# Tensor-engine wait before the last-chunk transposes in the second block's neighbourhood attention, final pass

A Trainium2 kernel in raw Bass, reviewed for correctness before it was run.

## The reference

~~~python
import math
import jax, jax.numpy as jnp
from jax import lax
import numpy as np
D_MODEL = 1024
BATCH = 1
SEQ = 1024
DEPTH = 1
MIX_WIDTH = D_MODEL
ATT_WIDTH = MIX_WIDTH // 2
POOL_WIDTH = MIX_WIDTH - ATT_WIDTH
HEAD_DIM = 64
N_Q_HEADS = ATT_WIDTH // HEAD_DIM
N_KV_HEADS = 2
Q_PER_KV = N_Q_HEADS // N_KV_HEADS
KV_WIDTH = N_KV_HEADS * HEAD_DIM
Q_BLOCK = 128
GRID_W = 64
AXIS_ROPE_DIM = HEAD_DIM // 2
ROPE_THETA = 10000.0
POOL_WINDOWS = (2, 4, 8, 16)
N_POOL_GROUPS = len(POOL_WINDOWS)
POOL_GROUP_DIM = POOL_WIDTH // N_POOL_GROUPS
IN_PROJ_WIDTH = ATT_WIDTH + 2 * KV_WIDTH + POOL_WIDTH
D_FF = 2816
CONV_W = 3
N_MOD = 6
EPS = 1e-6
def rmsnorm(x, g):
    xf = x.astype(jnp.float32)
    y = xf * lax.rsqrt(jnp.mean(xf * xf, axis=-1, keepdims=True) + EPS)
    return (y * g.astype(jnp.float32)).astype(x.dtype)
def axial_rope_tables(T):
    rows = T // GRID_W
    row = jnp.repeat(jnp.arange(rows), GRID_W).astype(jnp.float32)
    col = jnp.tile(jnp.arange(GRID_W), rows).astype(jnp.float32)
    inv = 1.0 / (ROPE_THETA ** (jnp.arange(0, AXIS_ROPE_DIM, 2, dtype=jnp.float32) / AXIS_ROPE_DIM))
    ang_r = row[:, None] * inv[None, :]
    ang_c = col[:, None] * inv[None, :]
    return jnp.cos(ang_r), jnp.sin(ang_r), jnp.cos(ang_c), jnp.sin(ang_c)
def rotate_chunk(u, cos, sin):
    half = AXIS_ROPE_DIM // 2
    u1, u2 = u[..., :half], u[..., half:]
    cos = cos[None, :, None, :]
    sin = sin[None, :, None, :]
    return jnp.concatenate([u1 * cos - u2 * sin, u2 * cos + u1 * sin], axis=-1)
def apply_axial_rope(u, tables):
    cr, sr, cc, sc = tables
    uf = u.astype(jnp.float32)
    out = jnp.concatenate([rotate_chunk(uf[..., :AXIS_ROPE_DIM], cr, sr),
                           rotate_chunk(uf[..., AXIS_ROPE_DIM:], cc, sc)], axis=-1)
    return out.astype(u.dtype)
def blocked_gqa(q, k, v):
    B, T = q.shape[0], q.shape[1]
    nb = T // Q_BLOCK
    q = q * jnp.asarray(1.0 / math.sqrt(HEAD_DIM), q.dtype)
    qb = q.reshape(B, nb, Q_BLOCK, N_KV_HEADS, Q_PER_KV, HEAD_DIM).transpose(1, 0, 2, 3, 4, 5)
    def one_block(qblk):
        s = jnp.einsum('bqkgd,bskd->bkgqs', qblk, k).astype(jnp.float32)
        p = jax.nn.softmax(s, axis=-1).astype(v.dtype)
        return jnp.einsum('bkgqs,bskd->bqkgd', p, v)
    o = lax.map(one_block, qb)
    return o.transpose(1, 0, 2, 3, 4, 5).reshape(B, T, N_Q_HEADS * HEAD_DIM)
def centred_mean_minus_self(u, w):
    B, T, C = u.shape
    uf = u.astype(jnp.float32)
    S = jnp.concatenate([jnp.zeros((B, 1, C), jnp.float32), jnp.cumsum(uf, axis=1)], axis=1)
    t = jnp.arange(T)
    lo = jnp.maximum(t - w // 2, 0)
    hi = jnp.minimum(t + w // 2 - 1, T - 1)
    win = S[:, hi + 1] - S[:, lo]
    cnt = (hi - lo + 1).astype(jnp.float32)[None, :, None]
    return (win / cnt - uf).astype(u.dtype)
def pool_mixer(u, w_pool, pool_scale):
    B, T, _ = u.shape
    ug = u.reshape(B, T, N_POOL_GROUPS, POOL_GROUP_DIM)
    pooled = jnp.stack([centred_mean_minus_self(ug[:, :, g], POOL_WINDOWS[g])
                        for g in range(N_POOL_GROUPS)], axis=2)
    mixed = jnp.einsum('btgc,gcd->btgd', pooled, w_pool)
    return mixed.reshape(B, T, POOL_WIDTH) * pool_scale
def conv_gated_ffn(h, w_up, conv_w, conv_b, w_down):
    u = h @ w_up
    up = jnp.pad(u, ((0, 0), (1, 1), (0, 0)))
    u = up[:, :-2] * conv_w[0] + up[:, 1:-1] * conv_w[1] + up[:, 2:] * conv_w[2] + conv_b
    gate, val = u[..., :D_FF], u[..., D_FF:]
    return (jax.nn.silu(gate) * val) @ w_down
def first_inputs(seed: int = 0) -> dict:
    key = jax.random.key(seed)
    ks = jax.random.split(key, 16)
    f32 = jnp.float32
    nrm = lambda k, shape, s: jax.random.normal(k, shape, f32) * s
    return {
        "x": nrm(ks[0], (BATCH, SEQ, D_MODEL), 1.0),
        "c": nrm(ks[1], (BATCH, D_MODEL), 1.0),
        "w_ada": nrm(ks[2], (DEPTH, D_MODEL, N_MOD * D_MODEL), 0.5 * D_MODEL ** -0.5),
        "b_ada": nrm(ks[3], (DEPTH, N_MOD * D_MODEL), 0.01),
        "norm1_g": 1.0 + nrm(ks[4], (DEPTH, D_MODEL), 0.02),
        "w_in": nrm(ks[5], (DEPTH, D_MODEL, IN_PROJ_WIDTH), D_MODEL ** -0.5),
        "q_norm_g": 1.0 + nrm(ks[6], (DEPTH, HEAD_DIM), 0.02),
        "k_norm_g": 1.0 + nrm(ks[7], (DEPTH, HEAD_DIM), 0.02),
        "w_pool": nrm(ks[8], (DEPTH, N_POOL_GROUPS, POOL_GROUP_DIM, POOL_GROUP_DIM), POOL_GROUP_DIM ** -0.5),
        "pool_scale": 1.0 + nrm(ks[9], (DEPTH, POOL_WIDTH), 0.1),
        "w_out": nrm(ks[10], (DEPTH, MIX_WIDTH, D_MODEL), MIX_WIDTH ** -0.5),
        "norm2_g": 1.0 + nrm(ks[11], (DEPTH, D_MODEL), 0.02),
        "w_up": nrm(ks[12], (DEPTH, D_MODEL, 2 * D_FF), D_MODEL ** -0.5),
        "conv_w": nrm(ks[13], (DEPTH, CONV_W, 2 * D_FF), CONV_W ** -0.5),
        "conv_b": nrm(ks[14], (DEPTH, 2 * D_FF), 0.01),
        "w_down": nrm(ks[15], (DEPTH, D_FF, D_MODEL), D_FF ** -0.5),
    }
def first_block(x, c, w_ada, b_ada, norm1_g, w_in, q_norm_g, k_norm_g, w_pool, pool_scale,
              w_out, norm2_g, w_up, conv_w, conv_b, w_down):
    B, T, D = x.shape
    tables = axial_rope_tables(T)
    c_act = jax.nn.silu(c)
    for l in range(DEPTH):
        mod = c_act @ w_ada[l] + b_ada[l]
        sh1, sc1, g1, sh2, sc2, g2 = [m[:, None, :] for m in jnp.split(mod, N_MOD, axis=-1)]
        h = rmsnorm(x, norm1_g[l]) * (1.0 + sc1) + sh1
        proj = h @ w_in[l]
        o0 = ATT_WIDTH
        o1 = o0 + KV_WIDTH
        o2 = o1 + KV_WIDTH
        q = proj[..., :o0].reshape(B, T, N_Q_HEADS, HEAD_DIM)
        k = proj[..., o0:o1].reshape(B, T, N_KV_HEADS, HEAD_DIM)
        v = proj[..., o1:o2].reshape(B, T, N_KV_HEADS, HEAD_DIM)
        u_pool = proj[..., o2:]
        q = apply_axial_rope(rmsnorm(q, q_norm_g[l]), tables)
        k = apply_axial_rope(rmsnorm(k, k_norm_g[l]), tables)
        att = blocked_gqa(q, k, v)
        pool = pool_mixer(u_pool, w_pool[l], pool_scale[l])
        mix = jnp.concatenate([att, pool], axis=-1) @ w_out[l]
        x = x + g1 * mix
        h2 = rmsnorm(x, norm2_g[l]) * (1.0 + sc2) + sh2
        x = x + g2 * conv_gated_ffn(h2, w_up[l], conv_w[l], conv_b[l], w_down[l])
    return x
CTX_LEN = 256
W_CONV = 512
W_FNO = 512
N_FGROUPS = 4
N_HEADS = 8
W_ATTN = N_HEADS * HEAD_DIM
WIN_H = 8
WIN_W = 16
Q_BLOCK_W = 16
K_BLOCK_W = 2 * WIN_W
N_BRANCH = 3
NEG_INF = -1e30
D_IN = 4 * W_CONV + 2 * W_FNO + 4 * W_ATTN + N_BRANCH * D_MODEL
KV_LO = 4 * W_CONV + 2 * W_FNO + W_ATTN
KV_HI = KV_LO + 2 * W_ATTN
def rmsnorm_2(x, g):
    xf = x.astype(jnp.float32)
    y = xf * lax.rsqrt(jnp.mean(xf * xf, axis=-1, keepdims=True) + EPS)
    return (y * g.astype(jnp.float32)).astype(x.dtype)
def split_proj(p):
    sizes = (W_CONV,) * 4 + (W_FNO,) * 2 + (W_ATTN,) * 4 + (D_MODEL,) * N_BRANCH
    points = np.cumsum(sizes)[:-1].tolist()
    return jnp.split(p, points, axis=-1)
def heads(t):
    return t.reshape(t.shape[0], t.shape[1], N_HEADS, HEAD_DIM)
def short_conv(u, w_conv, b_conv):
    up = jnp.pad(u, ((0, 0), (1, 1), (0, 0)))
    return up[:, :-2] * w_conv[0] + up[:, 1:-1] * w_conv[1] + up[:, 2:] * w_conv[2] + b_conv
def fourier_mix(u):
    b, l, w = u.shape
    ug = u.reshape(b, l, N_FGROUPS, w // N_FGROUPS).astype(jnp.float32)
    y = jnp.fft.fft2(ug, axes=(1, 3), norm='ortho').real
    return y.reshape(b, l, w).astype(u.dtype)
def context_attention(q, k, v):
    s = jnp.einsum('bqhd,bkhd->bhqk', q, k).astype(jnp.float32) * (HEAD_DIM ** -0.5)
    p = jax.nn.softmax(s, axis=-1).astype(v.dtype)
    o = jnp.einsum('bhqk,bkhd->bqhd', p, v)
    return o.reshape(o.shape[0], o.shape[1], W_ATTN)
def neighbourhood_attention(q, k, v, k_ctx, v_ctx, rpb):
    b, s, h, dh = q.shape
    rows = s // GRID_W
    kh = min(WIN_H, rows)
    n_cb = GRID_W // Q_BLOCK_W
    scale = HEAD_DIM ** -0.5
    q = q.reshape(b, rows, n_cb, Q_BLOCK_W, h, dh)
    k = k.reshape(b, rows, GRID_W, h, dh)
    v = v.reshape(b, rows, GRID_W, h, dh)
    qcol = np.arange(GRID_W).reshape(n_cb, Q_BLOCK_W)
    kcs = np.clip(np.arange(n_cb) * Q_BLOCK_W - WIN_W // 2, 0, GRID_W - K_BLOCK_W)
    kcol = kcs[:, None] + np.arange(K_BLOCK_W)[None, :]
    cs = np.clip(qcol - WIN_W // 2, 0, GRID_W - WIN_W)
    col_ok = (kcol[:, None, :] >= cs[..., None]) & (kcol[:, None, :] < cs[..., None] + WIN_W)
    dc_idx = np.clip(kcol[:, None, :] - qcol[..., None] + WIN_W - 1, 0, 2 * WIN_W - 2)
    rpb_col = rpb[:, :, dc_idx]
    mask = col_ok[:, :, None, :]
    def row_block(r):
        rs = jnp.clip(r - kh // 2, 0, rows - kh)
        qr = lax.dynamic_index_in_dim(q, r, axis=1, keepdims=False)
        kb = lax.dynamic_slice_in_dim(k, rs, kh, axis=1)[:, :, kcol]
        vb = lax.dynamic_slice_in_dim(v, rs, kh, axis=1)[:, :, kcol]
        dr_idx = rs + jnp.arange(kh) - r + (WIN_H - 1)
        bias = jnp.take(rpb_col, dr_idx, axis=1).transpose(0, 2, 3, 1, 4).astype(jnp.float32)
        s_loc = jnp.einsum('bnqhd,binchd->bhnqic', qr, kb).astype(jnp.float32) * scale + bias
        s_loc = jnp.where(mask, s_loc, NEG_INF)
        s_ctx = jnp.einsum('bnqhd,bkhd->bhnqk', qr, k_ctx).astype(jnp.float32) * scale
        n_loc = kh * K_BLOCK_W
        sc = jnp.concatenate([s_loc.reshape(b, h, n_cb, Q_BLOCK_W, n_loc), s_ctx], axis=-1)
        p = jax.nn.softmax(sc, axis=-1).astype(v.dtype)
        p_loc = p[..., :n_loc].reshape(b, h, n_cb, Q_BLOCK_W, kh, K_BLOCK_W)
        p_ctx = p[..., n_loc:]
        return (jnp.einsum('bhnqic,binchd->bnqhd', p_loc, vb)
                + jnp.einsum('bhnqk,bkhd->bnqhd', p_ctx, v_ctx))
    o = lax.map(row_block, jnp.arange(rows))
    return o.transpose(1, 0, 2, 3, 4, 5).reshape(b, s, W_ATTN)
def merge_branches(pieces, attn_o, w_conv, b_conv, w_br_a, w_br_f, w_br_c, w_out):
    a_x, a_b, a_c, a_z, f_u, f_z, _q, _k, _v, c_z, g_a, g_f, g_c = pieces
    silu, sig = jax.nn.silu, jax.nn.sigmoid
    y_a = (a_b * short_conv(a_c * a_x, w_conv, b_conv) * silu(a_z)) @ w_br_a
    y_f = (fourier_mix(f_u) * silu(f_z)) @ w_br_f
    y_c = (attn_o * silu(c_z)) @ w_br_c
    return (sig(g_a) * y_a + sig(g_f) * y_f + sig(g_c) * y_c) @ w_out
def hybrid_layer(x, ctx, c, c_ctx, norm_g, w_ada, b_ada, w_in, b_in, w_conv, b_conv,
                 rpb, w_br_a, w_br_f, w_br_c, w_out, update_ctx):
    mod_l = jax.nn.silu(c) @ w_ada + b_ada
    mod_c = jax.nn.silu(c_ctx) @ w_ada + b_ada
    sh_l, sc_l, gt_l = jnp.split(mod_l[:, None, :], 3, axis=-1)
    sh_c, sc_c, gt_c = jnp.split(mod_c, 3, axis=-1)
    h_lat = rmsnorm_2(x, norm_g) * (1.0 + sc_l) + sh_l
    h_ctx = rmsnorm_2(ctx, norm_g) * (1.0 + sc_c) + sh_c
    pl = split_proj(h_lat @ w_in + b_in)
    if update_ctx:
        pc = split_proj(h_ctx @ w_in + b_in)
        k_c, v_c = pc[7], pc[8]
    else:
        k_c, v_c = jnp.split(h_ctx @ w_in[:, KV_LO:KV_HI] + b_in[KV_LO:KV_HI], 2, axis=-1)
    k_c, v_c = heads(k_c), heads(v_c)
    o_lat = neighbourhood_attention(heads(pl[6]), heads(pl[7]), heads(pl[8]), k_c, v_c, rpb)
    x_new = x + gt_l * merge_branches(pl, o_lat, w_conv, b_conv, w_br_a, w_br_f, w_br_c, w_out)
    if update_ctx:
        o_ctx = context_attention(heads(pc[6]), k_c, v_c)
        ctx = ctx + gt_c * merge_branches(pc, o_ctx, w_conv, b_conv, w_br_a, w_br_f, w_br_c, w_out)
    return x_new, ctx
def second_inputs(seed: int = 0) -> dict:
    key = jax.random.key(seed)
    ks = jax.random.split(key, 17)
    f32 = jnp.float32
    nrm = lambda k, shape, s: jax.random.normal(k, shape, f32) * s
    return {
        'x': nrm(ks[0], (BATCH, SEQ, D_MODEL), 1.0),
        'c': nrm(ks[1], (BATCH, D_MODEL), 1.0),
        'ctx': nrm(ks[2], (BATCH, CTX_LEN, D_MODEL), 1.0),
        'c_ctx': nrm(ks[3], (D_MODEL,), 1.0),
        'norm_g': 1.0 + nrm(ks[4], (DEPTH, D_MODEL), 0.05),
        'w_ada': nrm(ks[5], (DEPTH, D_MODEL, 3 * D_MODEL), 0.5 * D_MODEL ** -0.5),
        'b_ada': nrm(ks[6], (DEPTH, 3 * D_MODEL), 0.01),
        'w_in': nrm(ks[7], (DEPTH, D_MODEL, D_IN), D_MODEL ** -0.5),
        'b_in': nrm(ks[8], (DEPTH, D_IN), 0.01),
        'w_conv': nrm(ks[9], (DEPTH, 3, W_CONV), 3 ** -0.5),
        'b_conv': nrm(ks[10], (DEPTH, W_CONV), 0.01),
        'rpb': nrm(ks[11], (DEPTH, N_HEADS, 2 * WIN_H - 1, 2 * WIN_W - 1), 0.1),
        'w_br_a': nrm(ks[12], (DEPTH, W_CONV, D_MODEL), W_CONV ** -0.5),
        'w_br_f': nrm(ks[13], (DEPTH, W_FNO, D_MODEL), W_FNO ** -0.5),
        'w_br_c': nrm(ks[14], (DEPTH, W_ATTN, D_MODEL), W_ATTN ** -0.5),
        'w_out': nrm(ks[15], (DEPTH, D_MODEL, D_MODEL), D_MODEL ** -0.5),
        'final_g': 1.0 + nrm(ks[16], (D_MODEL,), 0.05),
    }
def second_block(x, c, ctx, c_ctx, norm_g, w_ada, b_ada, w_in, b_in, w_conv, b_conv,
              rpb, w_br_a, w_br_f, w_br_c, w_out, final_g):
    for l in range(DEPTH):
        x, ctx = hybrid_layer(x, ctx, c, c_ctx, norm_g[l], w_ada[l], b_ada[l], w_in[l], b_in[l],
                              w_conv[l], b_conv[l], rpb[l], w_br_a[l], w_br_f[l], w_br_c[l],
                              w_out[l], update_ctx=(l < DEPTH - 1))
    return rmsnorm_2(x, final_g)
def setup_inputs(seed=0):
    out = dict(first_inputs(seed))
    for name, value in second_inputs(seed + 1).items():
        if name != "x":
            out[name + "_2"] = value
    return out
def reference(
    x, c, w_ada, b_ada, norm1_g, w_in, q_norm_g, k_norm_g, w_pool, pool_scale, w_out, norm2_g,
    w_up, conv_w, conv_b, w_down, c_2, ctx_2, c_ctx_2, norm_g_2, w_ada_2, b_ada_2, w_in_2,
    b_in_2, w_conv_2, b_conv_2, rpb_2, w_br_a_2, w_br_f_2, w_br_c_2, w_out_2, final_g_2,
):
    x = first_block(
        x, c, w_ada, b_ada, norm1_g, w_in, q_norm_g, k_norm_g, w_pool, pool_scale, w_out,
        norm2_g, w_up, conv_w, conv_b, w_down,
    )
    return second_block(
        x, c_2, ctx_2, c_ctx_2, norm_g_2, w_ada_2, b_ada_2, w_in_2, b_in_2, w_conv_2, b_conv_2,
        rpb_2, w_br_a_2, w_br_f_2, w_br_c_2, w_out_2, final_g_2,
    )
_drawn_inputs = setup_inputs
def setup_inputs(seed=0):
    import zlib
    import numpy as np
    out = dict(_drawn_inputs(seed))
    spreads = {}
    factors = {'b_ada': 5.099,
     'norm1_g': 8.0,
     'q_norm_g': 8.0,
     'k_norm_g': 8.0,
     'pool_scale': 2.876,
     'norm2_g': 8.0,
     'conv_b': 8.0,
     'ctx_2': 6.136,
     'c_ctx_2': 2.859,
     'norm_g_2': 3.98,
     'b_ada_2': 8.0,
     'b_in_2': 8.0,
     'b_conv_2': 64.0,
     'rpb_2': 200.0}
    for name, (base, spread) in spreads.items():
        noise = np.random.default_rng([zlib.crc32(name.encode()), seed]).standard_normal(out[name].shape)
        drawn = base * np.exp(spread * noise) if base else spread * noise
        out[name] = __import__('jax').numpy.asarray(drawn.astype(out[name].dtype))
    for name, factor in factors.items():
        out[name] = (out[name] * factor).astype(out[name].dtype)
    return out
~~~

## The kernel before

This version deadlocked:

~~~text
DeadlockException: Deadlock detected!
simulate(): machine quiescent with 25 timeline(s) still parked — deadlock:
  core 0 I-11368: parked on SemWait { wait: SyncWait { sync_type: semaphore, id: 216, ant_name: Some("pv2_done"), wait_mode: sem_ge_imm, wait_value: Some(49), wait_reg: None }, receive_overhead_ns: 7 }
  core 0 I-11370: parked on DeviceAcquire { device: Engine { engine: DVE, component: WAIT_STAGE }, role: OTHER, parts: DeviceParts { mask: 65535, mode: 0 } }
  core 0 I-11372: parked on DeviceAcquire { device: Engine { engine: DVE, component: WAIT_STAGE }, role: OTHER, parts: DeviceParts { mask: 65535, mode: 0 } }
  core 0 I-11374: parked on DeviceAcquire { device: Engine { engine: DVE, component: WAIT_STAGE }, role: OTHER, parts: DeviceParts { mask: 65535, mode: 0 } }
  core 0 I-1649: parked on SemWait { wait: SyncWait { sync_type: semaphore, id: 175, ant_name: Some("rc_ready"), wait_mode: sem_ge_imm, wait_value: Some(116), wait_reg: None }, receive_overhead_ns: 35 }
  core 0 I-1650: parked on DeviceAcquire { device: Engine { engine: Pool, component: WAIT_STAGE }, role: OTHER, parts: DeviceParts { mask: 65535, mode: 0 } }
  core 0 I-1652: parked on DeviceAcquire { device: Engine { engine: Pool, component: WAIT_STAGE }, role: OTHER, parts: DeviceParts { mask: 65535, mode: 0 } }
  core 0 I-1653: parked on DeviceAcquire { device: Engine { engine: Pool, component: WAIT_STAGE }, role: OTHER, parts: DeviceParts { mask: 65535, mode: 0 } }
[cut]
~~~

Parts that the change does not touch are left out, as marked.

~~~python
import math
from contextlib import ExitStack, contextmanager
import numpy as np
import concourse.bass as bass
from concourse import mybir
F32 = mybir.dt.float32
F32R = mybir.dt.float32r
ACT = mybir.ActivationFunctionType
ALU = mybir.AluOpType
AX = mybir.AxisListType
P = 128
D = 1024
T = 1024
KD = D // P
TT = T // P
HALF = 512
HD = 64
NQ, NKV = 8, 2
FF = 2816
FC = FF // P
GROUPS = (8, 8, 6)
POOL_W = (2, 4, 8, 16)
GRID = 64
ROWS = T // GRID
CTX = 256
KH, KW, QW = 8, 32, 16
NLOC = 12 * KW
NB = GRID // QW
EPS = 1e-6
NEG = -1e30
FEW = 16
KCS = [min(max(n * QW - 8, 0), GRID - KW) for n in range(NB)]
KIND = [0, 1, 1, 2]
SCALE = HD ** -0.5
NKEY = NLOC + CTX
NCH = 4 * NB + 2
NDFT = 2 * 4 * HALF + 2 * P + HALF
PARTS = ((0, 1, 2), (3, 4))
HALVES = (slice(0, HALF), slice(HALF, T))
# ... lines 40 to 48 left out
IN_ORDER = ("k", "v", "p0", "q0", "p1", "m0", "q1", "p2", "m1", "q2", "p3", "m2", "q3", "m3")
MIX_AT = [IN_ORDER.index(f"m{g}") for g in range(4)]
POOL_AT = [IN_ORDER.index(f"p{g}") for g in range(4)]
TURN_AT = [IN_ORDER.index(name) for name in ("k", "q0", "q1", "q2", "q3")]
MIXES, POOLS = {n: g for g, n in enumerate(MIX_AT)}, {n: g for g, n in enumerate(POOL_AT)}
TURNS = {n: m for m, n in enumerate(TURN_AT)}
ADA_LATE, ADA_FFN, PER_CHUNK = list(range(24, 40)), [*range(40, 48), *range(60, 72)], 5
ADA2_AT = {0: 3, 1: 3, 3: 3, 6: 3}
N_UP, N_DOWN = [], []
# ... lines 58 to 63 left out
N_F = N_ATT2 + 16
N_GF = N_F + 8
N_GC = N_GF + 16
N_A = N_GC + 16
N_GA = N_A + 16
N_OUT2 = N_GA + 16
_VECS = [("b_ada", 48), ("norm1_g", 8), ("pool_scale", 4), ("norm2_g", 8), ("conv_w", 132), ("conv_b", 44),
         ("b_ada_2", 24), ("norm_g_2", 8), ("b_in_2", 64), ("w_conv_2", 12), ("b_conv_2", 4), ("final_g_2", 8),
         ("q_norm_g", 1), ("k_norm_g", 1)]
VCOL, NVEC = {}, 0
# ... lines 74 to 76 left out
_CONSTS = [("ident", 128), ("headmean", 128), ("rot", 128), ("headsel", 2), ("one", 1), ("eps", 1), ("zero", 1), ("edge", 64)]
CCOL, NCONST = {}, 0
# ... lines 79 to 97 left out
def build(nc, A, out):
    ctx = ExitStack()
    with ctx:
        BASE = 16512
        def at(name, kb, shape, dt=F32):
            return nc.alloc_sbuf_tensor_at(name, shape, dt, offset=BASE + int(kb * 1024))
        def sem(name):
            return ctx.enter_context(nc.semaphore(name))
        XT = at("XT", 0, [P, KD, T])
        QN = at("QN", 0, [P, 4, T])
        KN = at("KN", 16, [P, T])
        VN = at("VN", 20, [P, T])
        ROPE1 = at("ROPE1", 24, [P, T])
        ROPE2 = at("ROPE2", 28, [P, T])
        KHI = at("KHI", 24, [P, T], F32R)
        KLO = at("KLO", 28, [P, T])
        QST = [at(f"QST{s}", 24 + 4 * s, [P, NQ, P], F32R) for s in range(2)]
        HH = at("HH", 32, [P, KD, T], F32R)
        HL = at("HL", 64, [P, KD, T], F32R)
        SQ = [at(f"SQ{s}", 64 + 4 * s, [P, T]) for s in range(2)]
        PTH = at("PTH", 32, [P, TT, 4, P], F32R)
        PTL = at("PTL", 48, [P, TT, 4, P], F32R)
        EX = [at(f"EX{s}", kb, [P, T]) for s, kb in enumerate((64, 68, 16, 20))]
        VTOK = at("VTOK", 72, [P, TT, NKV, P], F32R)
        C1B = at("C1B", 80, [P, D])
        QH = at("QH", 88, [P, 4, P], F32R)
        QL = at("QL", 90, [P, 4, P])
        OT = at("OT", 92, [P, 4, P])
        OTMP = at("OTMP", 94, [P, HALF])
        ADA1 = [at(f"ADA1{j}", 96 + 16 * j, [P, 4, D]) for j in range(4)]
        C1A = at("C1A", 188, [P, D])
        SQS = at("SQS", 72, [P, T])
# ... lines 130 to 132 left out
        MH = at("MH", 96, [P, KD, T], F32R)
        ML = at("ML", 128, [P, KD, T], F32R)
        COS = at("COS", 96, [P, T])
        SIN = at("SIN", 100, [P, T])
        PLH = at("PLH", 104, [P, T], F32R)
        PLL = at("PLL", 108, [P, T], F32R)
        PAD = 8
        UP = at("UP", 128, [P, T + 2 * PAD])
        WINS = [at("WIN0", 132.5, [P, T + 2 * PAD]), at("WIN1", 137, [P, T + 2 * PAD])]
        GH = at("GH", 96, [P, 8, T], F32R)
        GL = at("GL", 128, [P, 8, T], F32R)
        CX = at("CX", 152, [P, KD, CTX])
        SQC = at("SQC", 120, [P, KD, CTX])
        HCH = at("HCH", 120, [P, KD, CTX], F32R)
        HCL = at("HCL", 152, [P, KD, CTX], F32R)
        BIAS = [at(f"BIAS{half}", 4.5 * half, [P, 3, NLOC]) for half in range(2)]
# ... lines 149 to 158 left out
        CBF = at("CBF", 96, [P, 4, T])
        DFT = at("DFT", 0, [P, NDFT])
        VW = at("VW", 20, [P, 8, P])
        VROW = at("VROW", 24, [P, P])
        FE = at("FE", 25, [P, HALF + 1])
        FO = at("FO", 27.25, [P, HALF])
        SB = at("SB", 29.25, [P, HALF])
        ALT = at("ALT", 31.25, [P, 4])
        BRH = at("BRH", 128, [P, 4, T], F32R)
        BRL = at("BRL", 144, [P, 4, T], F32R)
        CBL = at("CBL", 96, [P, 4, T], F32R)
        CBH = at("CBH", 112, [P, 4, T], F32R)
        S = at("S", 0, [P, KD, T])
        SL = at("SL", 0, [P, KD, T], F32R)
        SH = at("SH", 96, [P, KD, T], F32R)
        XT2 = at("XT2", 32, [P, KD, T])
        WF = [at(f"WF{s}", 160 + 4 * s, [P, KD, P]) for s in range(2)]
        ADA5 = at("ADA5", 108, [P, PER_CHUNK, D])
        JUNK = at("JUNK", 144, [P, D])
# ... lines 178 to 181 left out
        WH = [at(f"WH{s}", 168 + 4 * s, [P, KD, P], F32R) for s in range(2)]
        WL = [at(f"WL{s}", 176 + 4 * s, [P, KD, P], F32R) for s in range(2)]
        EV = [at(f"EV{s}", 184 + 4 * s, [P, T]) for s in range(2)]
        CV = [at(f"CV{s}", 192 + 4 * s, [P, T]) for s in range(2)]
        XN = (CV[0], CV[1], EV[0])
        KSH = at("KSH", 184, [P, NKV, T], F32R)
        KSL = at("KSL", 192, [P, NKV, T], F32R)
        VEC = at("VEC", 200, [P, NVEC])
        CON = at("CON", 200 + 1.5625, [P, NCONST])
# ... lines 191 to 196 left out
        SD = at("SD", small + 0.59375, [P, TT])
        RS = at("RS", small + 0.625, [P, TT])
        QSD = at("QSD", small + 0.65625, [P, TT, NQ])
        RSN = at("RSN", small + 1.15625, [P, TT, NQ])
        NIL = at("NIL", small + 0.5625, [P, 1])
        RC2 = at("RC2", small + 0.5, [P, 2])
        SD2 = at("SD2", small + 0.53125, [P, 2])
        MX = at("MX", small + 1.40625, [P, 8])
        NBI = at("NBI", small + 1.4375, [P, 8])
        SUM = at("SUM", small + 1.46875, [P, 8])
        RC = at("RC", small + 1.5, [P, 8])
        DG = [at(f"DG{s}", small + 1.625 + 0.5 * s, [P, P]) for s in range(2)]
# ... lines 209 to 215 left out
        acc = ctx.enter_context(nc.psum_tensor("acc", [P, 2, T], F32))
        turn = ctx.enter_context(nc.psum_tensor("turn", [P, T], F32))
        bank6 = ctx.enter_context(nc.psum_tensor("bank6", [P, HALF], F32))
        bank7 = ctx.enter_context(nc.psum_tensor("bank7", [P, HALF], F32))
        turns = [turn[:, 0:HALF], turn[:, HALF:], bank7[:, :]]
        consts_in, x_in, rope_in = sem("consts_in"), [sem(f"x_in{k}") for k in range(KD)], sem("rope_in")
        cond_in, cond_ready = sem("cond_in"), sem("cond_ready")
# ... lines 223 to 257 left out
        c2_done, c2_read = sem("c2_done"), sem("c2_read")
        scores2_done, nb2_ready, exp2_done, exn2_ready, pt2_done, pt2_ready, pv2_done, o2_ready = (
            sem("scores2_done"), sem("nb2_ready"), sem("exp2_done"), sem("exn2_ready"), sem("pt2_done"), sem("pt2_ready"),
            sem("pv2_done"), sem("o2_ready"))
        cbh_ready, cbl_ready = sem("cbh_ready"), sem("cbl_ready")
        dft_in, fold_ready, chan_done, vw_ready, seq_done, sb_ready, y_ready, brh_ready = (
# ... lines 264 to 437 left out
        def _(pool):
# ... lines 439 to 452 left out
            def stack_queries(it, s, step, done=None):
# ... lines 454 to 457 left out
                else:
                    b = step - 1
                    steps.settle()
                    if done is not None:
                        pool.wait_ge(exn_ready, done)
                    dst = QST[s % 2][64:128, :, :].rearrange("p (i j) q -> p i j q", j=2)[:, :, b, :]
# ... lines 464 to 528 left out
        def _(pe):
            def context_gemm(context, slot, k_n=KD):
                for k in range(k_n):
                    for w, x in ((WH, HCH), (WH, HCL), (WL, HCH)):
                        mm = pe.matmul(context[:, 0:CTX], w[slot][:, k, :], x[:, k, :],
                                       start=(k == 0 and w is WH and x is HCH), stop=(k == k_n - 1 and w is WL))
                mm.then_inc(c2_done, 1)
            def first_pair(n, q, context=None):
                pe.wait_ge(w_split, n + 2)
                if n >= 2:
                    pe.wait_ge(acc_read, n)
                if context is not None:
                    context_gemm(context, 0)
                def products(k, s, w, x):
                    for c in range(2):
                        mm = pe.matmul(acc[:, s, HALF * c:HALF * c + HALF], w[s][:, k, :], x[:, k, HALF * c:HALF * c + HALF],
                                       start=(k == 0 and w is WH and x is HH), stop=(k == KD - 1 and x is HL))
                    return mm
                for k in range(KD - 1):
# ... lines 548 to 560 left out
            def halves_pair(n, q, context=None):
                pe.wait_ge(w_split, n + 1)
                pe.wait_ge(acc_read, n - 1)
                if context is not None:
                    context_gemm(context, 0)
                def products(k, s, h, w, x):
                    return pe.matmul(acc[:, s, HALVES[h]], w[s][:, k, :], x[:, k, HALVES[h]],
                                     start=(k == 0 and w is WH and x is HH), stop=(k == KD - 1 and x is HL))
                def chunk(k, h, tiles):
                    pe.wait_ge(hh_ready, chunk_base(q) + h * KD + k + 1)
# ... lines 571 to 597 left out
            def gemm_by_halves(n, slot, hi, lo, k_n, q):
                pe.wait_ge(w_split, n + 1)
                pe.wait_ge(acc_read, n - 1)
                for h in range(2):
                    for k in range(k_n):
                        for w, x in ((WH, hi), (WH, lo), (WL, hi)):
                            mm = pe.matmul(acc[:, slot, HALVES[h]], w[slot][:, k, :], x[:, k, HALVES[h]],
                                           start=(k == 0 and w is WH and x is hi), stop=(k == k_n - 1 and w is WL))
                        if k == k_n - 1:
                            mm.then_inc(half_done if h == 0 else acc_done, 1)
# ... lines 608 to 611 left out
            def gemm(n, slot, hi, lo, k_n=KD, context=None, last_chunk=None):
                pe.wait_ge(w_split, n + 1)
                if not isinstance(n, int) or n >= 2:
                    pe.wait_ge(acc_read, n - 1)
                if context is not None:
                    context_gemm(context, slot, k_n)
                for k in range(k_n):
                    if k == k_n - 1 and last_chunk is not None:
                        pe.wait_ge(post_done, last_chunk)
                    for w, x in ((WH, hi), (WH, lo), (WL, hi)):
                        for c in range(2):
                            last = pe.matmul(acc[:, slot, HALF * c:HALF * c + HALF], w[slot][:, k, :],
                                             x[:, k, HALF * c:HALF * c + HALF],
                                             start=(k == 0 and w is WH and x is hi), stop=(k == k_n - 1 and w is WL))
                last.then_inc(acc_done, 1)
            def token_tiles(h):
                return range(TT) if h is None else range(4 * h, 4 * h + 4)
            def stats(q, sums, h=None):
                pe.wait_ge(sq_summed, norm_step(q, h))
# ... lines 631 to 663 left out
            for n in range(2, N_OUT1):
                if n in MIXES:
# ... lines 666 to 669 left out
                    for w, x in ((WH, PLH), (WH, PLL), (WL, PLH)):
                        for c in range(2):
                            mm = pe.matmul(acc[:, n % 2, HALF * c:HALF * c + HALF], w[n % 2][:, 0, :],
                                           x[:, HALF * c:HALF * c + HALF],
                                           start=(w is WH and x is PLH), stop=(w is WL))
                    mm.then_inc(acc_done, 1)
                else:
# ... lines 677 to 687 left out
            def scores(it, u):
# ... lines 689 to 694 left out
                for ks in (KSH, KSL):
                    for c in range(2):
                        mm = pe.matmul(acc[:, u % 2, HALF * c:HALF * c + HALF], QST[s][:, h, :],
                                       ks[:, h // 4, HALF * c:HALF * c + HALF], start=(ks is KSH), stop=(ks is KSL))
                mm.then_inc(scores_done, 1)
            def attend(it, last):
                def values(q, b):
# ... lines 702 to 704 left out
                    for k in range(TT):
                        if k % 4 == 0:
                            pe.wait_ge(ptl_ready, now + (2 + k // 4 + 1))
                        for x in (PTH, PTL):
                            mm = pe.matmul(bank6[:, P * c:P * c + 2 * P], VTOK[:, k, b % 2, :], x[:, k, c:c + 2, :],
                                           start=(k == 0 and x is PTH), stop=(k == TT - 1 and x is PTL))
                    mm.then_inc(pv_done, 1)
                for u in range(16):
# ... lines 713 to 716 left out
                    for h in range(2):
                        q = 2 * u + h
                        pe.wait_ge(ptl_ready, now + (h if q >= 2 else h + 1))
                        for k in range(4 * h, 4 * h + 4):
                            mm = pe.transpose(turns[q % 3][:, P * (k % 4):P * (k % 4) + P], EX[u % 4][:, P * k:P * k + P], ident)
                        mm.then_inc(pt_done, 1)
                    if u % 2 == 1:
                        if u < 13 or not last:
                            scores(it, u + 3)
                        if u == 15:
                            values(15, 3)
                    elif u > 0:
                        values(u - 1, (u - 2) // 4)
            pe.matmul(bank6[0:1, 0:1], one, one, start=True, stop=True).then_inc(pv_done, 2)
            for u in range(3):
                scores(0, u)
            with pe.Fori(0, 3) as it:
                attend(it, False)
            attend(3, True)
            pe.wait_ge(o_ready, 17)
            pe.wait_ge(ml_ready, 9)
            pe.wait_ge(mh_ready, 8)
            pe.wait_ge(exp_done, 64)
            def residual_tiles(q, n0, hi, lo, k_n, with_stats, last_chunk=None):
                for s in range(2):
                    gemm(n0 + s, s, hi, lo, k_n, last_chunk=last_chunk if s == 0 else None)
                with pe.Fori(1, 3 if with_stats else 4) as it:
                    for s in range(2):
                        gemm(it * 2 + (n0 + s), s, hi, lo, k_n)
                if with_stats:
                    gemm(n0 + 6, 0, hi, lo, k_n)
                    gemm_by_halves(n0 + 7, 1, hi, lo, k_n, q)
            residual_tiles(1, N_OUT1, MH, ML, KD, True)
            for g, gk in enumerate(GROUPS):
                if g == 0:
                    halves_pair(N_UP[0], 1)
                else:
                    gemm(N_UP[g], 0, HH, HL)
                    gemm(N_UP[g] + 1, 1, HH, HL)
                if g == 2:
                    pe.wait_ge(csq_ready, 1)
                    for t in range(2):
                        for k in range(KD):
                            mm = pe.matmul(bank6[:, 16 + t:17 + t], SQC[:, k, P * t:P * t + P], one,
                                           start=(k == 0), stop=(k == KD - 1))
                    mm.then_inc(cstat_done, 1)
                with pe.Fori(1, gk) as it:
                    for s in range(2):
                        gemm(it * 2 + (N_UP[g] + s), s, HH, HL)
                if g == 2:
                    pe.wait_ge(crs_ready, 1)
                    for t in range(2):
                        mm = pe.matmul(turn[:, P * t:P * t + P], RC2[:, t:t + 1].to_broadcast([P, P]), ident,
                                       start=True, stop=True)
                    mm.then_inc(crb_done, 1)
                pe.wait_ge(post_done, N_UP[g] + 2 * gk - 2)
                residual_tiles(2, N_DOWN[g], GH, GL, gk, g == 2, last_chunk=N_UP[g] + 2 * gk)
            pe.wait_ge(cxn_ready, 1)
            def turn_values(p, j):
                pe.transpose(turn[:, 0:P], ident, ident)
                for c in range(NCH - 2):
                    mm = pe.transpose(turn[:, HD * c:HD * c + HD], VT2[HD * j:HD * j + HD, P * c:P * c + P],
                                      ident[HD * j:HD * j + HD, HD * j:HD * j + HD])
                mm.then_inc(vt2_done, 1)
            def turn_context(j):
                for c in range(NCH - 2, NCH):
                    at = P + HD * c - 768
                    mm = pe.transpose(bank7[:, at:at + HD], VT2[HD * j:HD * j + HD, P * c:P * c + P],
                                      ident[HD * j:HD * j + HD, HD * j:HD * j + HD])
                return mm
            def scores2(it, u):
                j, half, c = u // 8 % 2, u // 4 % 2, u % NB
                a = acc[:, u % 2, :]
                if u % 8 == 0:
                    pe.wait_ge(q2_split, it * 2 + (u // 8 + 1))
                    pe.wait_ge(k2_split, it * 4 + (2 * (u // 8) + 2))
                if isinstance(it, int) and it == 0 and u < 2:
                    pe.wait_ge(acc_read, N_ATT2 + 4)
                else:
                    pe.wait_ge(exp2_done, it * 16 + (u - 1))
                q = Q2S[:, j, HALF * half + P * c:HALF * half + P * c + P]
                for part in (K2H, K2L):
                    rows = part[:, j, 0:T].rearrange("p (r c) -> p r c", c=GRID)
                    pe.matmul(a[:, P:P + NLOC], q, rows[:, 4 * half:4 * half + 12, KCS[c]:KCS[c] + KW],
                              start=(part is K2H), stop=(part is K2L))
                pe.matmul(a[:, HALF:HALF + CTX], q, KC2H[:, j, :], start=True, stop=False)
                pe.matmul(a[:, HALF:HALF + CTX], q, K2L[:, j, T:], start=False, stop=True).then_inc(scores2_done, 1)
            def piece(n, slot, ks):
                if 0 in ks:
                    pe.wait_ge(w_split, n + 1)
                for k in ks:
                    for w, x in ((WH, HH), (WH, HL), (WL, HH)):
                        for c in range(2):
                            mm = pe.matmul(turn[:, HALF * c:HALF * c + HALF], w[slot][:, k, :],
                                           x[:, k, HALF * c:HALF * c + HALF],
                                           start=(k == 0 and w is WH and x is HH), stop=(k == KD - 1 and w is WL))
                if KD - 1 in ks:
                    mm.then_inc(acc_done, 1)
            def next_pair(it, u):
                n = it * 4 + (N_ATT2 + 4)
                if u == 1:
                    pe.wait_ge(vtok2_ready, it * 4 + 4)
                    pe.wait_ge(w_split, n + 1)
                    context_gemm(turn, 0)
                elif u in (2, 3):
                    if u == 2:
                        pe.wait_ge(c2_read, it * 2 + 3)
                    piece(n, 0, range(4 * u - 8, 4 * u - 4))
                elif u in (4, 5, 6, 7):
                    if u == 4:
                        pe.wait_ge(acc_read, n + 1)
                    piece(n + 1, 1, range(2 * u - 8, 2 * u - 6))
                elif u == 8:
                    pe.wait_ge(acc_read, n + 2)
                    pe.wait_ge(w_split, n + 3)
                    context_gemm(turn, 0)
                elif u in (9, 10, 11):
                    if u == 9:
                        pe.wait_ge(c2_read, it * 2 + 4)
                    piece(n + 2, 0, (range(0, 4), range(4, 6), range(6, 8))[u - 9])
                elif u == 12:
                    pe.wait_ge(acc_read, n + 3)
                    turn_values(it + 1, 0)
                elif u in (13, 14):
                    if u == 13:
                        pe.wait_ge(vtok2_ready, it * 4 + 6)
                    piece(n + 3, 1, (range(0, 4), range(4, 6))[u - 13])
            def turn_first(it, u):
                pe.wait_ge(exn2_ready, it * 32 + (2 * u + 2))
                if u > 0:
                    pe.wait_ge(pt2_ready, it * 32 + (2 * u - 1))
                for k in range(4):
                    mm = pe.transpose(bank6[:, P * k:P * k + P], EX2[u % 4][:, P * k:P * k + P], ident)
                mm.then_inc(pt2_done, 1)
            def turn_last(it, u, bank, context=None):
                pe.wait_ge(o2_ready, it * 16 + (u + 1))
                mm = pe.transpose(bank[:, 0:P], EX2[u % 4][:, HALF:NKEY], ident)
                if context is not None:
                    mm = turn_context(context)
                mm.then_inc(pt2_done, 1)
            def values2(it, u):
                j, half, c = u // 8, u // 4 % 2, u % NB
                if u == 0:
                    pe.wait_ge(vtok2_ready, it * 4 + 3)
                if u == 8:
                    pe.wait_ge(vtok2_ready, it * 4 + 4)
                pe.wait_ge(pt2_ready, it * 32 + (2 * u + 2))
                for k in range(NKEY // P):
                    kc = 4 * c + half + k if k < 3 else 4 * NB + k - 3
                    mm = pe.matmul(bank7[0:HD, P:2 * P], VTOK2[:, j, kc, :], PT2[u % 2][:, P * k:P * k + P],
                                   start=(k == 0), stop=(k == NKEY // P - 1))
                mm.then_inc(pv2_done, 1)
            def attend2(it, last):
                for u in range(16):
                    if u < 14 or not last:
                        scores2(it, u + 2)
                    turn_first(it, u)
                    if last and u > 0:
                        turn_last(it, u, turn)
                    if u > 0:
                        if u == 13 and not last:
                            pe.wait_ge(vtok2_ready, it * 4 + 5)
                        if last:
                            pe.wait_ge(o2_ready, it * 16 + u)
                        values2(it, u - 1)
                    if u == 0:
                        pe.wait_ge(acc_read, it * 4 + (N_ATT2 + 4))
                        pe.wait_ge(vtok2_ready, it * 4 + 2)
                        turn_values(it, 1)
                        turn_last(it, u, bank7, context=1)
                    elif not last and u < 15:
                        next_pair(it, u)
                        turn_last(it, u, bank7, context=0 if u == 12 else None)
                    elif not last:
                        piece(it * 4 + (N_ATT2 + 7), 1, (6,))
                        turn_last(it, u, bank7)
                        piece(it * 4 + (N_ATT2 + 7), 1, (7,))
                if last:
                    pe.wait_ge(o2_ready, it * 16 + 16)
                values2(it, 15)
            pe.wait_ge(hcl_ready, 1)
            halves_pair(N_ATT2, 2, context=bank7)
            pe.wait_ge(xn_ready, chunk_base(3))
            gemm(N_ATT2 + 2, 0, HH, HL, context=bank6)
            gemm(N_ATT2 + 3, 1, HH, HL)
            pe.wait_ge(acc_read, N_ATT2 + 3)
            pe.wait_ge(c2_read, 2)
            turn_values(0, 0)
            turn_context(0).then_inc(pt2_done, 1)
            scores2(0, 0)
            scores2(0, 1)
            with pe.Fori(0, 3) as it:
                attend2(it, False)
            attend2(3, True)
            pe.wait_ge(exp2_done, 64)
            pe.wait_ge(o2_ready, 65)
            COS_T, SIN_T = DFT[:, 0:4 * HALF], DFT[:, 4 * HALF:8 * HALF]
            COS_C, SIN_C = DFT[:, 8 * HALF:8 * HALF + P], DFT[:, 8 * HALF + P:8 * HALF + 2 * P]
            SIGNS = DFT[0:1, 8 * HALF + 2 * P:NDFT]
            def channels(it):
                pe.wait_ge(dft_in, 16)
                pe.wait_ge(fold_ready, it + 1)
                pe.wait_ge(y_ready, it * 2 + 1)
                for f, c, o in ((FE, COS_C, 0), (FO, SIN_C, HALF)):
                    for t in range(4):
                        pe.matmul(turn[:, o + P * t:o + P * t + P], f[:, P * t:P * t + P], c, start=True, stop=True)
                pe.matmul(bank6[0:1, 0:P], FE[:, HALF:HALF + 1], COS_C, start=True, stop=True)
                pe.matmul(bank6[:, P:P + 1], COS_C, ALT[:, 2:3], start=True, stop=True).then_inc(chan_done, 1)
            def tokens(it):
                pe.wait_ge(vw_ready, it * 2 + 2)
                for t in range(4):
                    pe.matmul(bank7[:, :], VW[:, t, :], COS_T[:, HALF * t:HALF * t + HALF], start=(t == 0), stop=False)
                pe.matmul(bank7[:, :], VROW[0:1, :], SIGNS, start=False, stop=True)
                for t in range(4):
                    mm = pe.matmul(bank6[:, :], VW[:, 4 + t, :], SIN_T[:, HALF * t:HALF * t + HALF], start=(t == 0), stop=(t == 3))
                mm.then_inc(seq_done, 1)
            gemm(N_F, 0, HH, HL)
            gemm(N_F + 1, 1, HH, HL)
            channels(0)
            with pe.Fori(1, 4) as it:
                n = it * 2 + N_F
                gemm(n, 0, HH, HL)
                tokens(it - 1)
                gemm(n + 1, 1, HH, HL)
                channels(it)
            tokens(3)
            def gates(n0, hi, lo, sem_, value):
                with pe.Fori(0, KD) as it:
                    gemm(it * 2 + n0, 0, HH, HL)
                    pe.wait_ge(sem_, value)
                    gemm(it * 2 + (n0 + 1), 1, hi, lo, 4)
            gates(N_GF, BRH, BRL, post_done, N_GF)
            gates(N_GC, CBH, CBL, cbl_ready, 1)
            with pe.Fori(0, 8) as it:
                for s in range(2):
                    gemm(it * 2 + (N_A + s), s, HH, HL)
            gates(N_GA, BRH, BRL, post_done, N_GA)
            pe.wait_ge(post_done, N_OUT2 - 2)
            residual_tiles(3, N_OUT2, SH, SL, KD, True, last_chunk=N_OUT2)
            stats(3, SQS, 1)
            spread_rs(3, 1)
        @block.scalar
        def _(act):
            steps = Steps(act, act_step)
            def evac_wait(n):
                act.wait_ge(acc_done, n + 1)
                if not isinstance(n, int) or n >= 2:
                    act.wait_ge(post_done, n - 1)
            def square(q, k, slot, src):
                act.wait_ge(sq_used, square_base(q) + k - 1)
                act.activation(SQ[slot][:, :], src, ACT.Square).then_inc(sq_ready, 1)
            def square_half(q, h, stream):
                act.wait_ge(half_added, 2 * (q - 1) + h + 1)
                act.activation(turn[:, HALVES[h]], stream[:, KD - 1, HALVES[h]], ACT.Square).then_inc(half_squared, 1)
            def root(q, h=None):
                tiles = slice(0, TT) if h is None else slice(4 * h, 4 * h + 4)
                act.wait_ge(stat_done, norm_step(q, h))
                act.activation(SD[:, tiles], bank6[:, tiles], ACT.Sqrt, bias=eps, scale=1.0 / D).then_inc(sd_ready, 1)
            def modulate(q, shift):
                for k in range(KD):
                    act.wait_ge(xn_ready, q * KD + k + 1)
                    act.activation(HH[:, k, :], XN[k % 3][:, :], ACT.Identity, bias=shift(k)).then_inc(hh_ready, 1)
            def modulate_by_halves(q, shift):
                for h in range(2):
                    for k in range(KD):
                        act.wait_ge(xn_ready, chunk_base(q) + h * KD + k + 1)
                        act.activation(HH[:, k, HALVES[h]], XN[k % 3][:, HALVES[h]], ACT.Identity, bias=shift(k)
                                       ).then_inc(hh_ready, 1)
                        if h == 0 and k == 0:
                            square_half(q, 1, XT)
                        if h == 0 and k == 2:
# ... lines 988 to 1175 left out
            def values_by_key(p, j):
                if isinstance(p, int) and j == 0:
                    act.wait_ge(pt2_done, 1)
                act.activation(VTOK2[:, j, NCH - 2:, :], bank7[:, 3 * P:].rearrange("p (c d) -> p c d", d=HD), ACT.Copy
                               ).then_inc(vtok2_ready, 1)
                act.wait_ge(vt2_done, p * 2 + (j + 1))
                act.activation(VTOK2[:, j, 0:NCH - 2, :], turn[:, :].rearrange("p (c d) -> p c d", d=HD), ACT.Copy
                               ).then_inc(vtok2_ready, 1)
            def turned_first(it, u):
                act.wait_ge(pt2_done, it * 32 + (2 * u + 2))
                if u >= 2:
                    act.wait_ge(pv2_done, it * 16 + (u - 1))
                act.activation(PT2[u % 2][:, 0:HALF], bank6[:, :], ACT.Copy).then_inc(pt2_ready, 1)
            def turned_last(it, u, bank):
                act.wait_ge(pt2_done, it * 32 + (2 * u + 3))
                act.activation(PT2[u % 2][:, HALF:NKEY], bank[:, 0:P], ACT.Copy).then_inc(pt2_ready, 1)
            def exponents2(it, u):
                act.wait_ge(nb2_ready, it * 16 + (u + 1))
# ... lines 1194 to 1237 left out
            def attend2(it, last):
                for u in range(16):
# ... lines 1240 to 1244 left out
                    if not last or u == 0:
                        turned_last(it, u, bank7)
                    if u == 0:
                        values_by_key(it, 1)
# ... lines 1249 to 1253 left out
            act.wait_ge(c2_done, 1)
            context_keys(0, bank7)
            act.wait_ge(acc_done, n + 2)
            queries(0, acc[:, 1, :])
# ... lines 1258 to 1277 left out
            attend2(3, True)
            act.wait_ge(o2_ready, 65)
            act.activation(CBH[:, :, :], CBF[:, :, :], ACT.Copy).then_inc(cbh_ready, 1)
            def channels(it):
# ... lines 1282 to 1332 left out
        def _(dve):
# ... lines 1334 to 1337 left out
            def invert(q, h=None):
                tiles = slice(0, TT) if h is None else slice(4 * h, 4 * h + 4)
                dve.wait_ge(sd_ready, norm_step(q, h))
                dve.reciprocal(RS[:, tiles], SD[:, tiles]).then_inc(rs_ready, 1)
# ... lines 1342 to 1556 left out
            def residual_tiles(n0, gate, q=None, arrivals=None, stream=XT, before_last=None):
                def pair(it):
                    for s in range(2):
# ... lines 1560 to 1563 left out
                        dve.scalar_tensor_tensor(out=x, in0=acc[:, s, :], scalar=gate(it * 2 + s), in1=x,
                                                 op0=ALU.mult, op1=ALU.add).then_inc(acc_read, 1)
                        if q is not None and not (isinstance(it, int) and it == 0 and s == 0):
                            sum_squares(it * 2 + (s - 1), 1 - s)
                def sum_squares(k, slot):
# ... lines 1569 to 1600 left out
                else:
                    pair(0)
                    with dve.Fori(1, 4 if q is None else 3) as it:
                        pair(it)
                if q is not None:
                    last_pair()
                else:
# ... lines 1608 to 1690 left out
            def gather2(it, u):
# ... lines 1692 to 1696 left out
                grid = branch[:, HALF * half:HALF * half + HALF].rearrange("p (r c) -> p r c", c=GRID)[:, :, QW * c:QW * c + QW]
                dve.tensor_tensor(grid, bank7[0:HD, P:2 * P].rearrange("p (r c) -> p r c", c=QW), grid, ALU.mult
                                  ).then_inc(o2_ready, 1)
            def keys_low(p, j, b):
                dve.wait_ge(k2_hi, p * 4 + (2 * j + b + 1))
# ... lines 1702 to 1731 left out
            keys_low(0, 1, 0)
            dve.tensor_copy(MX[:, 6:7], eps).then_inc(o2_ready, 1)
            largest2(0, 0)
            largest2(0, 1)
# ... lines 1736 to 1738 left out
            attend2(3, True)
            dve.wait_ge(o2_ready, 65)
            dve.tensor_copy(MX[:, 6:7], eps).then_inc(post_done, 16)
            dve.wait_ge(post_done, N_F)
# ... lines 1743 to 1755 left out
            def unfold(it):
                dve.wait_ge(sb_ready, it + 1)
                y = CV[0]
                dve.tensor_tensor(y[:, 0:HALF], bank7[:, :], SB[:, :], ALU.subtract)
                dve.tensor_tensor(y[:, HALF + 1:T], bank7[:, HALF - 1:0:-1], SB[:, HALF - 1:0:-1], ALU.add).then_inc(y_ready, 1)
                steps.did(dve.tensor_copy(y[:, HALF:HALF + 1], ALT[:, 3:4]))
                dve.wait_ge(y_ready, it * 2 + 2)
# ... lines 1763 to 1836 left out
def layout(x):
# ... lines 1838 to 1890 left out
    pos = np.stack([np.repeat(np.arange(ROWS), GRID), np.tile(np.arange(GRID), ROWS)]).astype(np.float32)
# ... lines 1892 to 1912 left out
    dft = np.concatenate([rows(np.cos(ang_t)), rows(np.sin(ang_t)), np.cos(ang_c) * norm, np.sin(ang_c) * norm,
                          np.tile(1.0 - 2.0 * (t % 2), (P, 1))], axis=1).astype(np.float32)
# ... lines 1915 to 1922 left out
def kernel(**inputs):
# ... lines 1924 to 1927 left out
    aps = {name: nc.dram_tensor(f"in_{name}", a.shape, mybir.dt.from_np(a.dtype), kind="ExternalInput").ap()
           for name, a in arrays.items()}
    out = nc.dram_tensor("out_xT", (KD, P, T), F32, kind="ExternalOutput").ap()
# ... lines 1931 to 1934 left out
~~~

## The change

In the final pass of the second block's attention, from step 1 on, the tensor engine transposes the fifth key chunk of each probability tile into `turn` instead of `bank7`, ahead of the previous step's value product. Because `bank7` is not touched there, the transpose no longer waits for the gather of the previous output. It waits instead on `pt2_ready`, which shows that the scalar engine has copied out the previous step's transposes. Passes that still use `bank7` keep the `o2_ready` wait.

~~~diff
--- before.py
+++ after.py
@@ -848,9 +848,12 @@
                 for k in range(4):
                     mm = pe.transpose(bank6[:, P * k:P * k + P], EX2[u % 4][:, P * k:P * k + P], ident)
                 mm.then_inc(pt2_done, 1)
             def turn_last(it, u, bank, context=None):
-                pe.wait_ge(o2_ready, it * 16 + (u + 1))
+                if bank is bank7:
+                    pe.wait_ge(o2_ready, it * 16 + (u + 1))
+                else:
+                    pe.wait_ge(pt2_ready, it * 32 + 2 * u)
                 mm = pe.transpose(bank[:, 0:P], EX2[u % 4][:, HALF:NKEY], ident)
                 if context is not None:
                     mm = turn_context(context)
                 mm.then_inc(pt2_done, 1)
~~~

## The check

The check is the build for the chip, then a run in the instruction-level simulator with its race detector on. The run must end, and the outputs must be finite and agree with the reference within bounds. The ways it can end:

A. it passes
B. a data race: two accesses to the same memory (SBUF, PSUM or DRAM) that nothing orders, a PSUM bank conflict among them
C. a semaphore race: a wait that different increments can meet, or an increment or clear that is not ordered with a wait and can change what the wait sees
D. deadlock or hang: instructions wait on each other for ever, whether the build finds the cycle, the simulator stops, or the run times out
E. NaN or inf turns up in an output or on the way
F. wrong values: finite, but they differ from the reference by more than the check allows
G. a read of memory that was never written or still holds another tile's data, or an access out of bounds
H. the build refuses the kernel: no space, an operand or instruction that the hardware rules do not allow, or a check of the builder such as low-precision accumulation
I. the chip stops the program with an error

## The review, before the run

**The old cycle.** `o2_ready` is seeded with 1, so `it * 16 + (u + 1)` means gather u-1 is done. In the last pass `turn_last(3, 1, turn)` waited for 50. That needs `gather2(3, 0)`, which waits for `pv2_done` 49 from `values2(3, 0)`, issued later on the same engine. The parked DVE wait on 49 matches. The new wait removes this cycle.

**Counts in the last pass.**
- `pt2_ready` gains two per step. At u the new wait is 96 + 2u, met when `turned_last(3, u-1)` completes. At u=1 it is 98, from `turned_last(3, 0, bank7)`, whose `turn_last` PE has already issued. No cycle.
- `pt2_done` is seeded with 1. `turn_first(3, 1)` makes 100 and `turn_last(3, 1)` makes 101, matching 2u+2 and 2u+3.
- `values2(3, u-1)` now sits behind `o2_ready` >= 48 + u, which is gather u-2. At u=1 that is 49, the gather of (2, 15). The final wait of 64 is gather 14. No cycle found.

**bank7.** In passes 0 to 2 every call passes `bank7`, so behaviour is unchanged. In the last pass `values2(3, 0)` waits for `vtok2_ready` 15 before writing `bank7`. That follows both ACT reads of the bank, in `turned_last(3, 0, bank7)` and the context copy. Safe.

**EX2 and PT2.** `turn_first` waits for both `exn2_ready` increments of u, which covers the columns `HALF:NKEY` that `turn_last` reads. `turned_first` waits for `pv2_done` of u-2 before rewriting `PT2[u % 2]`, and `turned_last` follows on ACT. Safe.

**turn, u >= 2.** PE writes `turn[:, 0:P]` after `turned_last(3, u-1, turn)` has read it. Ordered by the new wait. The later `channels(0)` write is behind `values2(3, 15)`, which waits for `pt2_ready` 128. Safe.

**turn, u = 1: least trusted.** At u=0 PE runs `turn_values(3, 1)`, which fills both halves of `turn`. ACT drains it in `values_by_key(it, 1)` with `act.activation(VTOK2[:, j, 0:NCH - 2, :], turn[:, :]...)`, which raises `vtok2_ready` to 16. On ACT this read comes after `turned_last(it, u, bank7)`, the instruction that raises `pt2_ready` to 98. So 98 says nothing about the read of `turn`.

PE's other waits before `turn_last(3, 1, turn)`:
- `scores2(3, 3)` waits for `exp2_done` 50, the exponent of (3, 1).
- `turn_first(3, 1)` waits for `exn2_ready` 100 and `pt2_ready` 97.
- `vtok2_ready` is waited to 14 before `turn_values(3, 1)`, and to 15 only later in `values2(3, 0)`.

The exponent of (3, 1) could order the two only if ACT issued it after `values_by_key(3, 1)`. ACT's order is partly cut. However, the old deadlock left Pool waiting for `rc_ready` 116 = 64 + 48 + 4, assuming 64 increments from the first attention. That means step 2 had been inverted while `turned_last(3, 1)` could not run. Exponents therefore run ahead, and the exponent of (3, 1) most likely precedes the `values_by_key` read.

The ordinary passes protect this same reuse. `next_pair` at u=1 has `pe.wait_ge(vtok2_ready, it * 4 + 4)` before it writes `turn`. The last pass skips `next_pair` and has no equivalent. PE's write of `turn[:, 0:P]` and ACT's read of `turn[:, :]` therefore appear unordered, on the same bytes of one bank. The Trainium skill's PSUM page states that a TensorE write and a ScalarE access to one bank and quadrant at once is a collision that the hardware does not arbitrate. If the write landed first, value chunks 0 and 1 of the second head would be wrong.

**Numerics, shapes and build.** The transpose is still [P, P] float32 in one bank. The identity test `bank is bank7` is static Python. Nothing new here.

Chances: A 0.19, B 0.68, C 0.02, D 0.05, E 0.01, F 0.03, G 0.01, H 0.01, I 0.00

Forecast: B

## The result

The version failed with a data race.

~~~text
PsumBankConflict: PSUM bank conflict (core 0): PE WRITE(turn) and the earlier Activation READ(turn) both use PSUM bank 4, partitions 0-31, and nothing orders them: the earlier instruction is Activation instruction #754 and engine PE is only synchronized with Activation instructions through #752. Two engines may not access one 2048-byte PSUM bank within the same 32-partition quadrant at the same time, reads included and whether or not their bytes overlap (here partitions 0-127 on Activation and 0-127 on PE): the bank is one single-ported RAM per partition and the hardware does not arbitrate. On trn2 the NEFF runs to completion and NRT reports TRAINIUM_NC_ERROR_TYPE_PSUM_COLLISION (NRT_EXEC_COMPLETED_WITH_ERR, code 1004), a colliding read can return corrupted data and a colliding Activation or DVE write is mostly dropped; measured for every pairing of a PE write, an Activation read or write and a DVE read or write in one block, clean across quadrants and across banks. Order the two with a semaphore wait, or put them on different banks. (neuron-cc's scheduler fences such pairs, in a pass concourse does not run; Tile serializes the accesses to each PSUM bank.)
Prior Instruction I-8994 : ACT Activation wait:S[vt2_done]>=8 out=[dt.float32@VTOK2_104_set+1152:[[2304, 128], [1, 1024]]] in=[dt.float32@turn_set:[[1024, 128], [1, 1024]], 0, 1, 0] func=ActivationFunctionType.Copy  update:S[vtok2_ready]++1
Current Instruction I-6347 :  PE Matmult wait:S[pt2_ready]>=98 out=[dt.float32@turn_set:[[1024, 128], [1, 128]]] in=[dt.float32@CON_155_set:[[453, 128], [1, 128]], dt.float32@EX21_108_set+512:[[640, 128], [1, 128]]] start_tensor_calc=True stop_tensor_calc=True is_transpose=True tile_size=(128, 128) tile_position=(0, 0)  update:S[pt2_done]++1
~~~

## The repair

A later version passed the same check. Against the failing version:

~~~diff
--- before.py
+++ after.py
@@ -869,18 +869,20 @@
                     mm = pe.matmul(bank7[0:HD, P:2 * P], VTOK2[:, j, kc, :], PT2[u % 2][:, P * k:P * k + P],
                                    start=(k == 0), stop=(k == NKEY // P - 1))
                 mm.then_inc(pv2_done, 1)
             def attend2(it, last):
                 for u in range(16):
                     if u < 14 or not last:
                         scores2(it, u + 2)
                     turn_first(it, u)
                     if last and u > 0:
+                        if u == 1:
+                            pe.wait_ge(vtok2_ready, it * 4 + 4)
                         turn_last(it, u, turn)
                     if u > 0:
                         if u == 13 and not last:
                             pe.wait_ge(vtok2_ready, it * 4 + 5)
                         if last:
                             pe.wait_ge(o2_ready, it * 16 + u)
                         values2(it, u - 1)
                     if u == 0:
                         pe.wait_ge(acc_read, it * 4 + (N_ATT2 + 4))
~~~

## Why

**The fault.** In the last pass the tensor engine uses `turn` twice in a row, and nothing orders the second write after the scalar engine's read of the first result.

At u = 0 of `attend2(3, True)` the PE runs `turn_values(it, 1)`. It fills both banks of `turn` and raises `vt2_done`. It then issues `turn_last(it, u, bank7, context=1)`.

At u = 1 it reaches `turn_last(it, u, turn)`, which starts `mm = pe.transpose(bank[:, 0:P], ...)` into `turn[:, 0:P]`. The new wait is `pe.wait_ge(pt2_ready, it * 32 + 2 * u)`, which is 96 + 2 = 98. The tool prints `wait:S[pt2_ready]>=98` on the PE instruction, so this is the call with it = 3, u = 1.

On the scalar engine, step u = 0 runs these three activations in a row, in this order:
1. `turned_last(it, u, bank7)`, which raises `pt2_ready` to 98.
2. The context copy out of `bank7` in `values_by_key(it, 1)`, which raises `vtok2_ready` to 15.
3. The copy out of `turn[:, :]`, behind `act.wait_ge(vt2_done, p * 2 + (j + 1))` = 8, which raises `vtok2_ready` to 16.

The prior instruction prints `wait:S[vt2_done]>=8`, so it is the third. The value 98 proves only the first. The message fits: the PE is ordered through Activation #752 and the read of `turn` is #754. With three consecutive activations, #752 is the `turned_last` copy and #753 the context copy.

No other PE wait helps. `turn_first` waits for `pt2_ready` 97 and `exn2_ready` 100. `scores2(3, 3)` waits for `exp2_done` 50, and the tool's #752 shows that this exponent does not come after the read. `values2(3, 0)` waits for `vtok2_ready` 15, but it is issued later and 15 is one short.

**Where it came from.** The missing order was not created by the edited line alone. Before the change, the PE stopped at `o2_ready` 50 in this same call, which needs the gather of `values2(3, 0)`, issued later on the PE. The write to `turn` was never reached. Removing that cycle exposed it. In passes 0 to 2 the reuse is guarded by `pe.wait_ge(vtok2_ready, it * 4 + 4)` in `next_pair` at u = 1, and the last pass never calls `next_pair`.

**The repair.** It adds `if u == 1:` and `pe.wait_ge(vtok2_ready, it * 4 + 4)` before `turn_last(it, u, turn)`. With it = 3 the value is 16, raised only when the third activation completes. It is a real order on the right event, so it cures the race. It closes no cycle, as the passing run shows: the activation's own wait is for `vt2_done` 8, which the PE raised at u = 0. One wait is enough, because from u = 2 the last reader of `turn` is the previous `turned_last`, which the `pt2_ready` wait covers. Every added line belongs to the cure, and the repaired version passed.

**Not settled.** The report shows accesses that nothing orders. It does not show that they overlapped in that run, or that any value came out wrong.

## On a chip

Yes, it could do harm whenever the two accesses overlap in time. The Trainium skill's PSUM page says that a TensorE write and a ScalarE read on one bank and quadrant are not arbitrated, raise `PSUM_COLLISION` with status 1004 and mostly return wrong data to the reader; a transpose that landed before the read would also replace value chunks 0 and 1 of the second head, which follows from the code. No chip run is shown.

## The review in hindsight

The review forecast B and named the pair of instructions the tool reported. The deciding step was putting the scalar engine's own order beside the semaphore value: "On ACT this read comes after `turned_last(it, u, bank7)`, the instruction that raises `pt2_ready` to 98. So 98 says nothing about the read of `turn`." The second step was the comparison with `next_pair`, whose guard at u = 1 the last pass skips; the repair adds that same wait.

Its weakest link was the exponent of step 1, which would have ordered the two had it been issued after the read. The argument from `rc_ready` 116 rests on an assumed total for the first attention, and it shows that the step 2 exponent precedes `turned_last(3, 1)`, not strictly that the step 1 exponent precedes the read of `turn`. The review said "most likely", and the relevant scalar-engine lines are left out above. The tool's #752 closes the point.

## What to carry to other kernels

When a wait is replaced to break a deadlock, check again every buffer written behind it, because code the machine never reached has had no race check. For each reuse of a PSUM bank, find the last reader on each engine and wait for a semaphore value that proves this reader complete, such as the one it raises itself; an increment from an earlier instruction of the same engine does not cover it. When a final trip is peeled and skips a helper, list the waits inside that helper and see which of them the peeled trip still needs.
